# A change to a kernel

A Trainium2 kernel in raw Bass. Each change is traced through the code before it is run; then its result is given, and at the end why.

## The inputs

From the reference program:

~~~python
D_MODEL = 1024
BATCH = 1
SEQ = 512
DEPTH = 2
GRID_W = 64
CTX_LEN = 256
EPS = 1e-6
CONV_DIM = 512
CONV_WIDTH = 31
MLSTM_HEADS = 4
MLSTM_QK = 64
MLSTM_V = 128
MLSTM_CHUNK = 64
AB_SIZES = (CONV_DIM, CONV_DIM, MLSTM_HEADS * MLSTM_QK, MLSTM_HEADS * MLSTM_QK,
            MLSTM_HEADS * MLSTM_V, MLSTM_HEADS * MLSTM_V, 4 * MLSTM_HEADS)
AB_IN = sum(AB_SIZES)
AB_OUT = CONV_DIM + MLSTM_HEADS * MLSTM_V
MLA_HEADS = 16
MLA_Q_LORA = 512
MLA_KV_LORA = 256
MLA_NOPE = 64
MLA_ROPE = 32
MLA_V = 64
MLA_QK = MLA_NOPE + MLA_ROPE
MLA_IN = MLA_Q_LORA + MLA_KV_LORA + MLA_ROPE
ROPE_BASE = 10000.0
ATTN_BLOCK = 128
FFN_DIM = 2816
FFN_CONV_WIDTH = 3
DA_HEADS = 4
DA_HEAD_DIM = 64
DA_V_DIM = 2 * DA_HEAD_DIM
DA_QK = 2 * DA_HEADS * DA_HEAD_DIM
DA_WIDTH = DA_HEADS * DA_V_DIM
DIL_GROUPS = ((128, 1), (512, 4), (2048, 16))
DB_HEADS = 8
DB_HEAD_DIM = 64
DB_WIDTH = DB_HEADS * DB_HEAD_DIM
N_BRANCH = 2
FFN_HIDDEN = -(-8 * D_MODEL // (3 * 256)) * 256
Q_BLOCK = 128
def setup_inputs(seed=0):
    out = dict(first_inputs(seed))
    for name, value in second_inputs(seed + 1).items():
        if name != "x":
            out[name + "_2"] = value
    return out
def setup_inputs(seed=0):
    import zlib
    import numpy as np
    out = dict(_drawn_inputs(seed))
    spreads = {}
    factors = {'ab_ln_b': 4.162,
     'mla_q_norm': 8.0,
     'mla_q_gain': 8.0,
     'mla_k_gain': 8.0,
     'ffn_conv_b': 4.343}
    for name, (base, spread) in spreads.items():
        noise = np.random.default_rng([zlib.crc32(name.encode()), seed]).standard_normal(out[name].shape)
        drawn = base * np.exp(spread * noise) if base else spread * noise
        out[name] = jnp.asarray(drawn.astype(out[name].dtype))
    for name, factor in factors.items():
        out[name] = (out[name] * factor).astype(out[name].dtype)
    return out
~~~

## The kernel

This version passes the check below. Parts that the changes do not touch are left out, as marked.

~~~python
from contextlib import ExitStack
import concourse.bass as bass
import numpy as np
from concourse import mybir
F32 = mybir.dt.float32
F32R = mybir.dt.float32r
ACT = mybir.ActivationFunctionType
ALU = mybir.AluOpType
AX_X = mybir.AxisListType.X
P = 128
D = 1024
KD = D // P
T, C = 512, 256
TC = T + C
SLOTS = 3
# ... lines 16 to 60 left out
G_MLA = [_take(7), _take(3)]
# ... lines 62 to 94 left out
def program(nc, stream, ada, xT, cT, cond, lam, pcol, cmat, trope, brope, bmask, out):
    with ExitStack() as ctx:
# ... lines 97 to 118 left out
        with nc.sbuf_tensor("arena", [P, ARENA], F32) as arena:
# ... lines 120 to 127 left out
        bank = [pB[:, 0:512], pB[:, 512:1024], pB2[:, :]]
# ... lines 129 to 147 left out
        def col(name, i=0, parts=slice(0, P)):
            return pc[parts, _cols[name] + i:_cols[name] + i + 1]
# ... lines 150 to 165 left out
        chunk_done = sem("chunk_done")
        evac = [sem(f"evac{b}") for b in range(SLOTS)]
# ... lines 168 to 173 left out
        sq_ready, sq_used, rt_ready, rstd_ready = sem("sq_ready"), sem("sq_used"), sem("rt_ready"), sem("rstd_ready")
# ... lines 175 to 203 left out
        def pe_wait_chunk(pe, g):
            pe.wait_ge(lo_ready, v(g + 1))
            pe.wait_ge(evac[g % SLOTS], v(g // SLOTS + 1))
# ... lines 207 to 213 left out
        def wt(s, kt, c0=0, c1=P):
# ... lines 215 to 217 left out
        def rows(hi, lo, width, kt, c0, c1, base=0):
# ... lines 219 to 239 left out
        def act_hi_part(act, g):
            if not (isinstance(g, Lin) and g.a) and v(g) >= G_ALL:
                return
            s = g % SLOTS
            act.wait_ge(raw_full[s], v((g // SLOTS + 1) * 16))
            act.wait_ge(chunk_done, v(g + 1))
            act.activation(w_hi[:, s, :], w_raw[:, s, :], ACT.Copy).then_inc(hi_ready, 1)
        def done(g):
            return v(g + (1 + SLOTS))
        def ev(g):
            return evac[g % SLOTS], v(g // SLOTS + 2)
        H, B = (h_hi, h_lo), (b_hi, b_lo)
        XH, XB = (xh_hi, xh_lo), (xb_hi, xb_lo)
        ctx_bank = [pT[:, 0:C], pT[:, 512:512 + C], pO[:, 0:C]]
        def act_square(act, name, kt, src, n, ready=None):
            c = NORMS.index(name)
            base = N_BASE[c]
            if ready is not None:
                act.wait_ge(*ready)
            if base + kt >= 2:
                act.wait_ge(sq_used, base + kt - 1)
            act.activation(sq[:, kt % 2, 0:n], src(kt), ACT.Square).then_inc(sq_ready, 1)
# ... lines 262 to 303 left out
        def act_high(act, name, kt, n, width, shift, dst):
            act.wait_ge(nt_ready, N_BASE[NORMS.index(name)] + kt + 1)
            o = dst[2] + kt * width
            if shift is None:
                act.activation(dst[0][:, o:o + n], nt[:, kt % 3, 0:n], ACT.Copy).then_inc(nhi_ready, 1)
            else:
                act.activation(dst[0][:, o:o + n], nt[:, kt % 3, 0:n], ACT.Identity, bias=shift(kt)).then_inc(nhi_ready, 1)
# ... lines 311 to 346 left out
        def dve_norm(dve, name, src, n, width, gain, shift=None, dst=None):
            for kt in range(N_KT[NORMS.index(name)] + 1):
                dve_norm_tile(dve, name, kt, src, n, width, gain, shift, dst)
# ... lines 350 to 451 left out
        cq, ckv = view(0, 4, T), view(2048, 2, TC)
# ... lines 453 to 459 left out
        def pe_out(pe, g0, src, width, n, kts=KD, ready=None):
# ... lines 461 to 488 left out
        def act_out(act, g0, made=2):
            items(act, KD + 2 - made, SLOTS, lambda m: act_hi_part(act, m + (g0 + made)))
        def dve_residual(dve, g0, m, dst, n, layer, part, stream_):
            dve.wait_ge(chunk_done, done(m + g0))
            src = pO[:, :] if g0 in (G_MLAOUT, G_ABOUT[0]) and m == 0 else bank[(m + g0) % SLOTS][:, 0:n]
            dve.scalar_tensor_tensor(dst[:, m, :], src, modc(layer, part, m, stream_), dst[:, m, :],
                                     ALU.mult, ALU.add).then_inc(evac[(m + g0) % SLOTS], 1)
# ... lines 496 to 540 left out
        def act_joint_ffn(act):
            for p, (j0, nj) in enumerate(PIECES):
                g0 = g_piece(0, p)
                if p:
                    act.wait_ge(chunk_done, done(g0 - 1))
                def body(j, made=False):
# ... lines 547 to 550 left out
                    act.wait_ge(chunk_done, done(g))
                    act.wait_ge(conv_ready, v(j + 1))
                    act.activation(gpad[:, s, 1:1 + T], bank[g % SLOTS][:, 0:T], ACT.Copy)
                    act.activation(gpad_c[:, s, 1:1 + C], ctx_bank[g % SLOTS], ACT.Copy).then_inc(evac[g % SLOTS], 1)
# ... lines 555 to 558 left out
                    act.wait_ge(*ev(g + 1))
# ... lines 560 to 567 left out
        def dve_joint_ffn(dve):
            for p, (j0, nj) in enumerate(PIECES):
                g0 = g_piece(0, p)
                if p:
                    dve.wait_ge(chunk_done, done(g0 - 1))
                def body(j):
# ... lines 574 to 577 left out
                    dve.wait_ge(*ev(g))
# ... lines 579 to 587 left out
                    dve.wait_ge(chunk_done, done(g + 1))
                    dve.wait_ge(act_lo, v(j + 1))
                    dve.tensor_tensor(vbuf[:, s, :], bank[(g + 1) % SLOTS][:, 0:T], cl, ALU.mult)
                    dve.tensor_tensor(vbuf_c[:, s, :], ctx_bank[(g + 1) % SLOTS], cc, ALU.mult).then_inc(evac[(g + 1) % SLOTS], 1)
# ... lines 592 to 595 left out
                def out_body(m):
                    g = m + (g0 + 2 * nj)
                    dve.wait_ge(chunk_done, done(g))
# ... lines 599 to 601 left out
                    dve.scalar_tensor_tensor(cm_, ctx_bank[g % SLOTS], modd(0, 5, m, 1), cm_, ALU.mult, ALU.add
                                             ).then_inc(evac[g % SLOTS], 1)
# ... lines 604 to 640 left out
        def act_ffn(act, call, n, conv, post=None):
            for p, (j0, nj) in enumerate(PIECES):
                g0 = g_piece(call, p)
                if p:
                    act.wait_ge(chunk_done, done(g0 - 1))
                def body(j, made=False):
# ... lines 647 to 650 left out
                    if conv:
                        act.wait_ge(chunk_done, done(g))
                        act.wait_ge(conv_ready, v(j + (call * F_TILES + 1)))
                        act.activation(gpad[:, s, 1:1 + n], bank[g % SLOTS][:, 0:n], ACT.Copy).then_inc(evac[g % SLOTS], 1)
# ... lines 655 to 657 left out
                    else:
                        act.wait_ge(*ev(g))
                        act.activation(cbuf[:, s, 0:n], cbuf[:, s, 0:n], ACT.Silu).then_inc(gelu_ready, 1)
                        act_hi_part(act, g + 3)
                    act.wait_ge(*ev(g + 1))
# ... lines 663 to 673 left out
        def dve_ffn(dve, call, n, conv, layer, out_body, last_body, last_norm):
            for p, (j0, nj) in enumerate(PIECES):
                g0 = g_piece(call, p)
                if p:
                    dve.wait_ge(chunk_done, done(g0 - 1))
                def body(j):
# ... lines 680 to 682 left out
                    if conv:
                        w = [dcol("ffn_w", j + (layer * 3 + i) * F_TILES) for i in range(3)]
                        dve.wait_ge(*ev(g))
# ... lines 686 to 693 left out
                    else:
                        dve.wait_ge(chunk_done, done(g))
                        dve.wait_ge(act_lo, v(J + 1))
                        dve.tensor_tensor(cbuf[:, s, 0:n], bank[g % SLOTS][:, 0:n], rstd, ALU.mult).then_inc(evac[g % SLOTS], 1)
                        dve.wait_ge(gelu_ready, v(J + 1))
                    dve.wait_ge(chunk_done, done(g + 1))
                    dve.wait_ge(act_lo, v(J + 1))
                    dve.tensor_tensor(vbuf[:, s, 0:n], bank[(g + 1) % SLOTS][:, 0:n], cbuf[:, s, 0:n], ALU.mult).then_inc(evac[(g + 1) % SLOTS], 1)
# ... lines 702 to 711 left out
        def residual_body(dve, dst, n, layer, stream_):
            def body(p, g0, m):
                dve.wait_ge(chunk_done, done(m + g0))
                xm = dst[:, dyn(m, 1), :].rearrange("p a b -> p (a b)")
                dve.scalar_tensor_tensor(xm, bank[(m + g0) % SLOTS][:, 0:n], modd(layer, 5, m, stream_), xm,
                                         ALU.mult, ALU.add).then_inc(evac[(m + g0) % SLOTS], 1)
            return body
        f_whole = sem("f_whole")
        def f_body(dve, l):
            def body(p, g0, m):
                dve.wait_ge(chunk_done, done(m + g0))
                fm = f[:, dyn(m, 1), :].rearrange("p a b -> p (a b)")
                if p == 0:
                    dve.tensor_copy(fm, bank[(m + g0) % SLOTS][:, :]).then_inc(evac[(m + g0) % SLOTS], 1)
                elif p + 1 < len(PIECES):
                    dve.tensor_tensor(fm, bank[(m + g0) % SLOTS][:, :], fm, ALU.add).then_inc(evac[(m + g0) % SLOTS], 1)
                else:
                    dve.tensor_tensor(fm, bank[(m + g0) % SLOTS][:, :], fm, ALU.add).then_inc(f_whole, 1)
                    dve.wait_ge(f_whole, v(m + (l * KD + 1)))
                    dve.tensor_tensor(fm, fm, rstd, ALU.mult).then_inc(evac[(m + g0) % SLOTS], 1)
# ... lines 732 to 749 left out
        def pe_gates(pe, i):
            if i == 1:
                pe.wait_ge(*ev(G_QKVO[0]))
                pe.wait_ge(*ev(G_QKVO[1]))
# ... lines 754 to 851 left out
        def dve_taps(dve, s, a, b):
            w = NTOK[s]
            for n in range(a, b):
                pair, m = divmod(n, TAPS)
                k = TAP_ORDER[m]
                for e in range(2):
# ... lines 858 to 860 left out
                    if m == 0:
                        dve.wait_ge(*ev(G_GLU[s] + 2 * j + 1))
# ... lines 863 to 911 left out
        def dve_ln_scale(dve, s):
            c = NORMS.index(LN[s])
            dve.wait_ge(rstd_ready, c + 1)
            for kt in range(CT):
                dve.scalar_tensor_tensor(u_at(s)(kt), u_at(s)(kt), col("ln_g", kt), ln_rstd[s], ALU.mult, ALU.mult).then_inc(nt_ready, 1)
            for kt in range(CT):
                dve.wait_ge(nt_ready, N_BASE[c] + kt + 1)
                dve.tensor_scalar(u_at(s)(kt), u_at(s)(kt), col("ln_b", kt), None, ALU.add).then_inc(ln_affine, 1)
# ... lines 920 to 933 left out
        expo = [flat(attT)[:, i * TC:(i + 1) * TC] for i in range(2)] + [under[:, 0, 1024:1024 + TC]]
        hflat = [under[:, 2, 0:TC], hsum[:, :, :].rearrange("p a b -> p (a b)")]
# ... lines 936 to 1009 left out
        def pe_mlstm(pe):
            pe.wait_ge(padded, 1)
            pe.wait_ge(ncm_ready, 1)
            for i in range(10, 13):
                pe.wait_ge(*ev(G_QKVO[1] + i))
# ... lines 1015 to 1030 left out
        def pe_about_part(pe, e, kt):
            s = (G_ABOUT[0] + e) % SLOTS
            last = pe_three(pe, about_bank(e), [(wt(s, kt), rows(*H, T, kt, 0, T))], kt == 0, kt == KD - 1)
            if kt == KD - 1:
                last.then_inc(chunk_done, 1)
        def pe_about(pe):
# ... lines 1037 to 1052 left out
            for m in range(SLOTS, KD):
                pe_chunk(pe, g + m, H, T, T)
            pe_added_sums(pe, "ffn_lat", T)
        def act_bias_rows(act, q):
# ... lines 1057 to 1059 left out
            act.activation(nbig[q % 2], half_of("N", q)[:, 0:TC], ACT.Copy).then_inc(ml_nb, 1)
# ... lines 1061 to 1084 left out
        def act_head_high(act, h):
            act.wait_ge(hs_val, h + 1)
            o = CT + h
            act.activation(h_hi[:, o * T:o * T + T], hflat[h % 2][:, C:TC], ACT.Copy).then_inc(hs_hi, 1)
            act.activation(b_hi[:, o * C:o * C + C], hflat[h % 2][:, 0:C], ACT.Copy).then_inc(hs_hi, 1)
        def act_mlstm(act):
# ... lines 1091 to 1094 left out
            for m in range(STEPS):
# ... lines 1096 to 1107 left out
                if m == 7:
                    act_hi_part(act, G_ABOUT[0] + 2)
                if m == STEPS - 3:
                    act.wait_ge(mod_ready, n_ada // KD)
                    for kt in range(2):
                        act_ln_high(act, 0, kt, H, T)
            act.wait_ge(ml_pv, STEPS)
            for kt in range(2, CT):
                act_ln_high(act, 0, kt, H, T)
# ... lines 1117 to 1120 left out
            for kt in range(CT):
                act_ln_high(act, 1, kt, B, C)
# ... lines 1123 to 1139 left out
                last = dve.scalar_tensor_tensor(pk, half_of("S", m)[:, a * P:b * P], QK_M ** -0.5, pk, ALU.mult, ALU.mult)
# ... lines 1141 to 1166 left out
        def dve_head_value(dve, h):
            dve.wait_ge(hs_turned, h + 1)
            dve.scalar_tensor_tensor(hflat[h % 2], half_of("F", h)[:, 0:TC], col("head_gain", h), sig_o[:, h, :], ALU.mult, ALU.mult
                                     ).then_inc(hs_val, 1)
        def dve_head_low(dve, h):
            o = CT + h
            dve.wait_ge(hs_hi, 2 * h + 1)
            dve.tensor_tensor(h_lo[:, o * T:o * T + T], hflat[h % 2][:, C:TC], h_hi[:, o * T:o * T + T].bitcast(F32), ALU.subtract).then_inc(hs_lo, 1)
            dve.wait_ge(hs_hi, 2 * h + 2)
            dve.tensor_tensor(b_lo[:, o * C:o * C + C], hflat[h % 2][:, 0:C], b_hi[:, o * C:o * C + C].bitcast(F32), ALU.subtract).then_inc(hs_lo, 1)
        def dve_mlstm(dve, link):
            dve_bias_diag(dve, 0)
            for m in range(STEPS):
# ... lines 1180 to 1203 left out
                if m >= STEPS - 2:
                    dve_ln_low(dve, 0, m - (STEPS - 2), H, T)
            for kt in range(2, CT):
                dve_ln_low(dve, 0, kt, H, T)
# ... lines 1208 to 1212 left out
            for kt in range(CT):
                dve_ln_low(dve, 1, kt, B, C)
        SRC = ((H, T), (B, C))
        def pe_glu(pe, s, first=0):
            items(pe, 2 * CT - first, SLOTS, lambda m: pe_chunk(pe, m + G_GLU[s], *SRC[s], NTOK[s]), first)
        def pe_glu_first(pe):
            for e in range(2):
                pe_wait_chunk(pe, G_GLU[0] + e)
            for kt in range(KD):
# ... lines 1222 to 1224 left out
                for e in range(2):
                    last = pe_three(pe, bank[e][:, :], [(wt(e, kt), rows(*H, T, kt, 0, T))], kt == 0, kt == KD - 1)
# ... lines 1227 to 1229 left out
            pe_chunk(pe, G_GLU[0] + 2, H, T, T)
# ... lines 1231 to 1234 left out
        def pe_qkvo(pe, s):
            src, width = SRC[s]
            for i in range(13):
                pe_chunk(pe, G_QKVO[s] + i, src, width, NTOK[s])
                if 5 < i <= 9:
                    k = s * HEADS_M + i - 6
                    pe.wait_ge(*ev(G_QKVO[s] + i - 1))
# ... lines 1242 to 1255 left out
        def act_sigmoid(act, g):
            act.wait_ge(chunk_done, done(g))
            act.activation(sig_g[g // 2 % 3][:, 0:T], bank[g % SLOTS][:, 0:T], ACT.Sigmoid).then_inc(evac[g % SLOTS], 1)
        def act_glu_first(act):
            g = G_GLU[0]
            xct, ctx_ready = tile_of(xc, C), (ctx_in, 16)
            act.wait_ge(lam_sums, 2 * LAYERS)
            for kt in range(KD):
                act_high(act, "mix_lat", kt, T, T, lambda k: modc(0, 0, k, 0), (*H, 0))
                if kt < 4:
                    act_strip_square(act, "mix_ctx", kt, xct, C, ctx_ready)
            act_hi_part(act, g + 2)
            for kt in range(4, KD - 1):
                act_strip_square(act, "mix_ctx", kt, xct, C, ctx_ready)
            act_hi_part(act, g + 3)
# ... lines 1271 to 1273 left out
            act_hi_part(act, g + 4)
            act_sigmoid(act, g + 2)
            act_hi_part(act, g + 5)
            act_root(act, "mix_ctx", C)
            for kt in range(KD):
                act_high(act, "mix_ctx", kt, C, C, lambda k: modc(0, 0, k, 1), (*B, 0))
        def act_glu(act, s, first=0):
            n = NTOK[s]
            for j in range(first, CT):
                g = G_GLU[s] + 2 * j
                act_hi_part(act, g + 2)
                act.wait_ge(chunk_done, done(g))
                if s * CT + j >= 3:
                    gp = g - 6 if j >= 3 else G_GLU[0] + 2 * (CT + j - 3)
                    act.wait_ge(*ev(gp + 1))
                act.activation(sig_g[(s * CT + j) % 3][:, 0:n], bank[g % SLOTS][:, 0:n], ACT.Sigmoid).then_inc(evac[g % SLOTS], 1)
                act_hi_part(act, g + 3)
        def dve_glu(dve, s, first=0, last=CT):
            n = NTOK[s]
            for j in range(first, last):
# ... lines 1294 to 1298 left out
                dve.wait_ge(*ev(g))
                dve.wait_ge(chunk_done, done(g + 1))
                dve.tensor_tensor(up[s][:, j, PADW:PADW + n], bank[(g + 1) % SLOTS][:, 0:n], sig_g[(s * CT + j) % 3][:, 0:n], ALU.mult
                                  ).then_inc(evac[(g + 1) % SLOTS], 1)
        def act_qkvo(act, s):
            n, c0 = NTOK[s], SEQ0[s]
            for i in range(13):
                g = G_QKVO[s] + i
                act_hi_part(act, g + 2)
                act.wait_ge(chunk_done, done(g))
                b = bank[g % SLOTS][:, 0:n]
                if i == 0:
                    act.activation(grow[:, c0:c0 + n], b[0:40, :], ACT.Identity, bias=col("gate_row", 0, slice(0, 40))).then_inc(evac[g % SLOTS], 1)
                elif i < 5:
                    act.activation((qm if i < 3 else km)[:, (i - 1) % 2, c0:c0 + n], b, ACT.Copy).then_inc(evac[g % SLOTS], 1)
                elif i < 9:
                    if s * HEADS_M + i >= 7:
                        act.wait_ge(vm_turned, s * HEADS_M + i - 6)
                    act.activation(vfeat[(i - 5) % 2][:, 0:n], b, ACT.Copy).then_inc(evac[g % SLOTS], 1)
                else:
                    act.activation(sig_o[:, i - 9, c0:c0 + n], b, ACT.Sigmoid).then_inc(evac[g % SLOTS], 1)
# ... lines 1320 to 1338 left out
        knope, krope = view(4608, TC), hsum[:, :, :].rearrange("p a b -> p (a b)")
        k_wide = view(7424, 4, TC)
# ... lines 1341 to 1344 left out
        k_rstd = flat(attA)[:, 0:TC]
        PART = (slice(0, C), slice(C, TC))
# ... lines 1347 to 1352 left out
        def o_place(p):
            return B if p < PAIRS_A // 2 else H
# ... lines 1355 to 1366 left out
        kr_sq, kr_step, max_ready, scores_seen = sem("kr_sq"), sem("kr_step"), sem("max_ready"), sem("scores_seen")
# ... lines 1368 to 1416 left out
        def pe_chunk_used(pe, g):
            pe.sem_inc(chunk_done, 1)
            if g < G_MLAOUT - SLOTS or g % SLOTS != 2:
                pe.sem_inc(evac[g % SLOTS], 1)
        def pe_turn(pe, turn):
# ... lines 1422 to 1432 left out
            elif what == "K":
                g = g_keys(n)
                pe_wait_chunk(pe, g)
                pe_three(pe, dst, [(wt(g % SLOTS, n % 2 * 2 + kt), rows(h_hi, h_lo, TC, kt, C, TC)) for kt in range(2)]).then_inc(k_proj, 1)
            elif what == "C":
                g = g_keys(n)
                pe_three(pe, dst[:, 0:C], [(wt(g % SLOTS, n % 2 * 2 + kt), rows(h_hi, h_lo, TC, kt, 0, C)) for kt in range(2)]).then_inc(k_proj, 1)
            elif what == "V":
                g = g_keys(2 * (n // 3))
                wv = [tuple(w_[:, g % SLOTS, 512 + kt * 256:768 + kt * 256] for w_ in (w_hi, w_lo)) for kt in range(2)]
                for t in (n % 3 * 2, n % 3 * 2 + 1):
                    last = pe_three(pe, dst[:, t % 2 * 256:t % 2 * 256 + 256],
                                    [(rows(h_hi, h_lo, TC, kt, t * P, (t + 1) * P), wv[kt]) for kt in range(2)])
# ... lines 1446 to 1448 left out
                r = ROPE_A[0][0]
                part = dst if n else dst[:, 0:C]
                pe.matmul(part, ones[r, :], rope_sum[n][r, :], start=True, stop=True).then_inc(rope_summed, 1)
            elif what == "SQ":
                pe.wait_ge(q_sq, 2 * n + 2)
                for e in range(2):
                    rows_of = (const("upto")[:, QK_A - 1:QK_A], const("from")[:, ROPE:ROPE + 1])[e]
                    for t in range(TB):
# ... lines 1457 to 1463 stand in the diff
                pe.wait_ge(k_total, 2 * n + 2)
                pe.matmul(dst[:, 0:C], by_pair, hsq_k[0], start=True, stop=True).then_inc(k_sum, 1)
            elif what == "AV":
                pe.wait_ge(a_ca, 8 * n + 8)
                pe.wait_ge(a_cd, 8 * n + 8)
                pe.wait_ge(va_copied, 3 * (n // 2) + 3)
                for kt in range(6):
                    for e in range(2):
# ... lines 1472 to 1483 left out
        def pe_unit_scores(pe, u):
# ... lines 1485 to 1492 left out
            for a, b in ((0, 512), (512, TC)):
# ... lines 1494 to 1516 left out
        def pe_mla_heads(pe):
            for turn in FIRST_TURNS:
                if turn == ("Q", 0):
                    pe.wait_ge(*ev(G_MLA[1] + 1))
                    pe.wait_ge(nlo_ready, norm_done("cq"))
                if turn == ("Q", 1):
                    pe_norm(pe, "ckv_ctx", C)
                if turn == ("K", 0):
                    pe.wait_ge(nlo_ready, norm_done("ckv_lat"))
                if turn == ("C", 0):
                    pe.wait_ge(nlo_ready, norm_done("ckv_ctx"))
# ... lines 1528 to 1553 left out
        def act_unit_exp(act, u):
# ... lines 1555 to 1559 left out
            act.activation(attP[:, u % 2, :], score[u % 2][:, 0:TC], ACT.Exp, bias=anm[:, u % 4:u % 4 + 1], scale=q_col(u),
# ... lines 1561 to 1566 left out
        def act_turn(act, turn):
# ... lines 1568 to 1570 left out
            if what == "Q":
# ... lines 1572 to 1576 left out
                act.activation(qraw[n % 2][r, :], src[r, :], ACT.Copy, scale=col("q_gain", n % 2, r))
                act.activation(hsq_q[n % 2], src, ACT.Square).then_inc(q_sq, 1)
            elif what == "K":
# ... lines 1580 to 1582 left out
                act.activation(knope[:, C:TC], src, ACT.Copy, scale=col("k_gain"))
                act.activation(hsq_k[1], src, ACT.Square).then_inc(k_sq, 1)
            elif what == "C":
                act.wait_ge(k_proj, 2 * n + 2)
                act.activation(knope[:, 0:C], src[:, 0:C], ACT.Copy, scale=col("k_gain"))
# ... lines 1588 to 1596 left out
            elif what == "SK":
                act.wait_ge(k_sum, 2 * n + 1)
                act.wait_ge(k_scaled, 2 * n)
                act.activation(k_rstd[:, C:TC], src, ACT.Ln, **w).then_inc(k_ln, 1)
# ... lines 1601 to 1617 left out
        def act_rope_squares(act, part, ready):
            r = ROPE_A[0][0]
            act.wait_ge(*ready)
            act.activation(rope_sum[part][r, :], krope[r, PART[part]], ACT.Square).then_inc(kr_sq, 1)
# ... lines 1622 to 1628 left out
            r = ROWS_A[n % 2]
            act.wait_ge(k_scaled, n + 1)
            act.activation(mla_k[r, n % 2, :], k_wide[r, 2 + n % 2, :], ACT.Copy).then_inc(k_high, 1)
        def act_mla_heads(act):
            for turn in FIRST_TURNS:
                act_turn(act, turn)
                if turn == ("Q", 0):
                    act_root(act, "ckv_ctx", C)
# ... lines 1637 to 1643 stand in the diff
                if turn == ("SQ", 0):
                    act_key_high(act, 0)
            act_unit_exp(act, 0)
            act_unit_exp(act, 1)
            act_key_high(act, 1)
            act_hi_part(act, G_HEADS + 3)
            for p in range(PAIRS_A):
                n, g = 2 * p + 2, G_HEADS + 3 * (p // 2)
                for s, beside in enumerate(turns_beside(p)):
# ... lines 1653 to 1662 left out
                    if p + 1 < PAIRS_A:
# ... lines 1664 to 1667 left out
                        if p % 2 and s == 4:
                            act_hi_part(act, g + 6)
                        if p % 2 == 0 and s in (4, 6):
                            act_hi_part(act, g + (4 if s == 4 else 5))
# ... lines 1672 to 1675 left out
        def dve_unit_max(dve, u):
            p = u % 4
            dve.wait_ge(a_s, u + 1)
            dve.tensor_reduce(amx[:, p:p + 1], score[u % 2][:, 0:TC], AX_X, ALU.max).then_inc(max_ready, 1)
# ... lines 1680 to 1687 left out
        def dve_query_turn(dve, n):
# ... lines 1689 to 1694 left out
            dve.scalar_tensor_tensor(mt1[r, :], src[r2, :], col("q_gain", b, r2), sinm[r2, :], ALU.mult, ALU.mult)
            dve.scalar_tensor_tensor(qraw[b][r, :], src[r, :], col("q_gain", b, r), cosm[r, :], ALU.mult, ALU.mult).then_inc(q_step, 1)
# ... lines 1697 to 1705 left out
        def dve_key_scale(dve, n):
# ... lines 1707 to 1712 left out
            dve.wait_ge(kr_step, 7)
# ... lines 1714 to 1736 left out
            dve.tensor_tensor(o_place(p)[1][:, o], o_row, o_place(p)[0][:, o].bitcast(F32), ALU.subtract).then_inc(o_lo, 1)
        def dve_mla_const(dve):
            dve.memset(by_pair[0:64, 0:64], 1.0)
            dve.memset(by_pair[0:64, 64:P], 0.0)
            dve.memset(by_pair[64:P, 0:64], 0.0)
            dve.memset(by_pair[64:P, 64:P], 1.0).then_inc(kr_step, 1)
        def dve_rope_keys(dve):
            r, r2, kr = slice(NOPE, QK_A), slice(QK_A, P), krope
# ... lines 1745 to 1754 stand in the diff
            dve.wait_ge(kr_sq, 2)
            dve.tensor_scalar(kr[r, 0:C], kr[r, 0:C], col("k_gain", 1, r), None, ALU.mult).then_inc(kr_step, 1)
            dve.wait_ge(kr_step, 5)
            dve.tensor_copy(kr[0:ROPE, :], kr[r, :])
            dve.tensor_copy(kr[QK_A:P, :], kr[r, :]).then_inc(kr_step, 1)
            dve.wait_ge(kr_step, 6)
# ... lines 1761 to 1770 stand in the diff
            dve_key_scale(dve, 0)
            dve_key_scale(dve, 1)
            dve_key_low(dve, 0)
            dve_query_turn(dve, 2)
            dve_unit_max(dve, 0)
            dve_unit_max(dve, 1)
            dve_key_low(dve, 1)
            dve_query_rope(dve, 2)
            for p in range(PAIRS_A):
# ... lines 1780 to 1782 left out
                if p + 1 == PAIRS_A:
                    dve.wait_ge(av_scaled, PAIRS_A - 1)
                    dve.sem_inc(evac[2], 1)
# ... lines 1786 to 1814 left out
        def pe_mla_in(pe):
            lat, ctx_ = G_MLA
            chunk = lambda j: pe_chunk(pe, lat + j, H, T, T)
            ctx_chunk = lambda j: pe_chunk(pe, ctx_ + j, B, C, C)
            pe_first_chunks(pe, lat, 2, normed("mla_lat"), H, T, T)
            pe_strip_sums(pe, "mla_ctx", 0, 4, C)
            chunk(2)
            pe_strip_sums(pe, "mla_ctx", 4, KD - 1, C)
            chunk(3)
            pe_strip_end(pe, "mla_ctx", C)
            chunk(4)
            chunk(5)
            for kt in range(2):
                pe_square_sum(pe, "cq", kt, T)
            chunk(6)
# ... lines 1830 to 1838 stand in the diff
            places += [ckv[:, j, 0:C] for j in range(2)] + [krope[r, 0:C]]
            g0 = G_MLA[0]
            def evacuate(j):
                g = g0 + j
                n = T if j < 7 else C
                rows_ = r if j in (6, 9) else slice(0, P)
                if j:
                    act_hi_part(act, g + 2)
                act.wait_ge(chunk_done, done(g))
                act.activation(places[j], bank[g % SLOTS][rows_, 0:n], ACT.Copy).then_inc(evac[g % SLOTS], 1)
            def highs(name, width, shift, dst):
                for kt in range(N_KT[NORMS.index(name)]):
                    act_high(act, name, kt, C if "ctx" in name else T, width, shift, dst)
            ctx_in = ev(g_ffn_end(0))
            act.preload_act_table_set(LN_EXP)
            for kt in range(4):
                act_strip_square(act, "mla_ctx", kt, tile_of(xc, C), C, ctx_in)
            evacuate(0)
            evacuate(1)
            for kt in range(4, KD - 1):
                act_strip_square(act, "mla_ctx", kt, tile_of(xc, C), C, ctx_in)
            evacuate(2)
            act_strip_part(act, "mla_ctx", C)
            act_strip_square(act, "mla_ctx", KD - 1, tile_of(xc, C), C, ctx_in)
            evacuate(3)
            act_hi_part(act, g0 + 6)
            act_root(act, "mla_ctx", C)
            highs("mla_ctx", C, lambda kt: modc(1, 0, kt, 1), (*B, 0))
            act.wait_ge(chunk_done, done(g0 + 4))
            act.activation(places[4], bank[(g0 + 4) % SLOTS][:, 0:T], ACT.Copy).then_inc(evac[(g0 + 4) % SLOTS], 1)
            for kt in range(2):
                act_square(act, "cq", kt, tile_of(cq), T)
            evacuate(5)
# ... lines 1872 to 1889 stand in the diff
                dve.wait_ge(chunk_done, done(g0 + m))
                if m >= 3:
                    dve.wait_ge(perm_b, m - 2)
                dve.scalar_tensor_tensor(nt[:, m % 3, :], bank[(g0 + m) % SLOTS][:, 0:T], modc(1, 5, m, 0), x[:, m, :], ALU.mult, ALU.add
                                         ).then_inc(evac[(g0 + m) % SLOTS], 1)
            return body
        def act_permute(act, g0):
            act.preload_act_table_set(LN_EXP)
            for m in range(KD):
                act_hi_part(act, g0 + 2 + m)
                if m == KD - 1:
                    act_hi_part(act, g0 + KD + 2)
                act.wait_ge(*ev(g0 + m))
                act.activation(x[:, m, :].rearrange("p (q j t) -> p q j t", q=TB, j=4),
                               nt[:, m % 3, :].rearrange("p (q t j) -> p q j t", q=TB, j=4), ACT.Copy).then_inc(perm_b, 1)
                act_added_square(act, "mixpre0", m, tile_of(x), T, (perm_b, m + 1))
# ... lines 1906 to 1963 left out
        def pe_products(pe, l, a, b):
            for pos in range(a, b):
# ... lines 1966 to 1970 left out
                (wh, wl), (hh, hl) = wt(s, kt), rows(*H, T, kt, 0, T)
# ... lines 1972 to 2027 left out
        def pe_weighted(pe, l, u, t):
            n, par = (l * TURNS + u) * TB + t, u % 2
            first, cnt = turn_chunks(u)
            if t == 0:
                for k in range(first + 2 * cnt // 3, first + cnt):
                    pe.wait_ge(*ev(G_DIFF[l] + k))
# ... lines 2034 to 2066 left out
        def pe_pairs(pe, l):
            g = G_DIFF[l]
            pe_first_chunks(pe, g, 2, normed(f"mixpre{l}"), H, T, T)
# ... lines 2070 to 2090 left out
        def act_chunk(act, l, k):
            g = G_DIFF[l] + k
            s = g % SLOTS
            act.wait_ge(chunk_done, done(g))
            if values_in([k]) and l * N_VS + V_NO[k]:
                act.wait_ge(v_turned, l * N_VS + V_NO[k])
            if k >= PAIR_CHUNKS:
                act.activation(sg[k - PAIR_CHUNKS], bank[s][:, :], ACT.Copy).then_inc(evac[s], 1)
# ... lines 2099 to 2117 left out
            act_hi_part(act, g + SLOTS)
        def act_values(act, l, k):
# ... lines 2120 to 2124 left out
            act.activation(vt[u % 2][:, kind(k)[1], :, :], bank[s][:, :].rearrange("p (a b) -> p a b", b=P), ACT.Copy).then_inc(evac[s], 1)
# ... lines 2126 to 2195 left out
        def dve_rope(dve, link, l, k):
# ... lines 2197 to 2203 left out
            dve.tensor_tensor(to, bank[s][:, :], cos2, ALU.mult).then_inc(evac[s], 1)
            dve.tensor_tensor(qsw[r % 2], qsw[r % 2], sin2, ALU.mult).then_inc(rope_step, 1)
            dve.wait_ge(rope_step, r + 1)
            dve.wait_ge(*ev(G_DIFF[l] + k))
# ... lines 2208 to 2262 left out
        def dve_value(dve, l, u):
            dve.wait_ge(o_turned, KD + l * TURNS + u + 1)
            if diff(u):
                dve.tensor_scalar(of, pO[:, :], col("subln", l), 1.0 - lambda_init(l), ALU.mult, ALU.mult).then_inc(o_val, 1)
# ... lines 2267 to 2320 left out
        def pe_merge(pe, l):
            pe.wait_ge(o_lo, KD + (l + 1) * TURNS)
            for m in range(KD):
# ... lines 2324 to 2326 left out
                pe_three(pe, bank[s][:, :], [(wt(s, kt), rows(*B, T, kt, 0, T)) for kt in range(4)])
                pe_three(pe, second(m), [(wt(s, kt), rows(*B, T, kt, 0, T)) for kt in range(4, 8)]).then_inc(chunk_done, 1)
                if m + 2 < KD:
                    for c in range(2):
                        pe_chunk(pe, g_gate(l, m + 2) + c, H, T, T)
# ... lines 2332 to 2334 left out
        def act_merge(act, l):
            for k in range(EARLY):
                act.wait_ge(*ev(G_MERGE[l] + k))
                act.activation(sg[k], sg[k], ACT.Sigmoid).then_inc(gates_ready, 1)
            for m in range(KD - 2):
                act.wait_ge(chunk_done, done(g_both(l, m)))
                act_hi_part(act, g_both(l, m) + SLOTS)
                for c in range(2):
                    g = g_gate(l, m + 2) + c
                    act.wait_ge(chunk_done, done(g))
                    act.wait_ge(*ev(g_both(l, m)))
                    act.activation(sg[m % 2 * 2 + c], bank[g % SLOTS][:, :], ACT.Sigmoid).then_inc(evac[g % SLOTS], 1)
                    act_hi_part(act, g + SLOTS)
            for m in range(KD):
                if m >= KD - 2:
                    act.wait_ge(chunk_done, done(g_both(l, m)))
                    act_hi_part(act, g_both(l, m) + SLOTS)
# ... lines 2352 to 2356 left out
        def dve_merge(dve, l):
            for m in range(KD):
                g = g_both(l, m)
                s = g % SLOTS
                dve.wait_ge(chunk_done, done(g))
# ... lines 2362 to 2365 left out
                else:
                    dve.wait_ge(*ev(g_gate(l, m) + 1))
                dve.tensor_tensor(tm[:, 0, :], bank[s][:, :], sg[m % 2 * 2], ALU.mult)
                dve.tensor_tensor(tm[:, 1, :], second(m), sg[m % 2 * 2 + 1], ALU.mult).then_inc(evac[s], 1)
                dve.wait_ge(*ev(g))
# ... lines 2371 to 2379 left out
        def dve_wout(dve, l):
            def body(m):
                dve.wait_ge(chunk_done, done(m + G_OUT[l]))
                dve.tensor_copy(f[:, dyn(m, 1), :].rearrange("p a b -> p (a b)"), bank[(m + G_OUT[l]) % SLOTS][:, :]).then_inc(evac[(m + G_OUT[l]) % SLOTS], 1)
# ... lines 2384 to 2386 left out
        def dve_post(dve, name, l, gain, before):
            c = NORMS.index(name)
            dve.wait_ge(rstd_ready, c + 1)
            for kt in range(KD + 1):
                if kt < KD:
                    if kt >= 3:
                        dve.wait_ge(x_ready, before * KD + kt - 2)
                    dve.scalar_tensor_tensor(nt[:, kt % 3, :], f[:, kt, :], col(gain, l * KD + kt), rstd, ALU.mult, ALU.mult
# ... lines 2395 to 2399 left out
        def dve_post_split(dve, l):
# ... lines 2401 to 2403 left out
            for kt in range(KD + 2):
                if kt < KD:
                    if kt >= 3:
                        dve.wait_ge(x_ready, 2 * l * KD + kt - 2)
                    dve.scalar_tensor_tensor(nt[:, kt % 3, :], f[:, kt, :], col("mix_post", l * KD + kt), rstd, ALU.mult, ALU.mult
# ... lines 2409 to 2413 left out
                if kt >= 2:
# ... lines 2415 to 2417 left out
                    dve.scalar_tensor_tensor(h_lo[:, o], x[:, k, :], col("ffn_pre", l * KD + k), h_hi[:, o].bitcast(F32),
                                             ALU.mult, ALU.subtract).then_inc(nlo_ready, 1)
        def act_scaled(act, l):
            name = f"ffnpre{l}"
            act.preload_act_table_set(LN_EXP)
            act.wait_ge(chunk_done, done(G_OUT[l] + KD - 1))
            for kt in range(KD):
                act.wait_ge(x_ready, 2 * l * KD + kt + 1)
                act.activation(h_hi[:, kt * T:kt * T + T], x[:, kt, :], ACT.Identity, scale=col("ffn_pre", l * KD + kt)).then_inc(nhi_ready, 1)
                if kt == KD - 1:
                    act_strip_part(act, name, T)
                act_strip_square(act, name, kt, tile_of(x), T, (x_ready, 2 * l * KD + kt + 1))
            act_root(act, name, T)
        def tile_of(t_, n=T):
            return lambda kt: t_[:, kt, 0:n]
        def gains(name, l):
            return lambda kt: col(name, l * KD + kt)
# ... lines 2435 to 2437 left out
        def _(sp):
# ... lines 2439 to 2452 left out
            sp.wait_ge(chunk_done, done(G_QKVO[0] + 12))
# ... lines 2454 to 2505 left out
        def _(pe):
# ... lines 2507 to 2521 left out
            pe_out_sums(pe, G_ABOUT[1], B, C, C, KD, None, "ffn_ctx")
# ... lines 2523 to 2527 left out
            for l in range(LAYERS):
# ... lines 2529 to 2532 left out
                pe_out_sums(pe, G_OUT[l], H, T, T, KD, lambda kt: (m_lo, l * KD + kt + 1), f"mixpost{l}")
                pe_ffn(pe, 2 + l, f"ffnpre{l}", T, T, f"ffnpost{l}")
        @block.scalar
        def _(act):
# ... lines 2537 to 2539 left out
            act_hi_part(act, 0)
            act_hi_part(act, 1)
            xt, xct = tile_of(x), tile_of(xc, C)
# ... lines 2543 to 2551 left out
            for m in range(KD):
                if m:
                    act_hi_part(act, G_ABOUT[1] + 2 + m)
                act_high(act, "ffn_lat", m, T, T, lambda kt: modc(0, 3, kt, 0), (*H, 0))
                if m == KD - 1:
                    act_strip_part(act, "ffn_ctx", C)
                act_strip_square(act, "ffn_ctx", m, xct, C, ev(G_ABOUT[1] + m))
            act_hi_part(act, G_FFN[0] + 2)
# ... lines 2560 to 2564 left out
            act_norm(act, "mla_lat", xt, T, T, None, lambda kt: modc(1, 0, kt, 0), (*H, 0), done(g_ffn_end(0)), squares=False)
# ... lines 2566 to 2571 left out
            act_norm(act, "mla_ffn", xt, T, T, None, lambda kt: modc(1, 3, kt, 0), (*H, 0),
                     done(G_MLAOUT + KD - 1), squares=False)
# ... lines 2574 to 2577 left out
            ft = tile_of(f)
            for l in range(LAYERS):
                act_norm(act, f"mixpre{l}", xt, T, T, None, None, (*H, 0), done(G_DIFF[l] - 1),
# ... lines 2581 to 2589 left out
        def _(dve):
            for b in range(SLOTS):
                dve.sem_inc(evac[b], 1)
# ... lines 2593 to 2609 left out
            xt, xct = tile_of(x), tile_of(xc, C)
# ... lines 2611 to 2616 left out
            dve_norm(dve, "mix_lat", xt, T, T, mods(0, 1, 0), mods(0, 0, 0), (*H, 0))
            dve_glu(dve, 0, 0, 1)
            dve_norm(dve, "mix_ctx", xct, C, C, mods(0, 1, 1), mods(0, 0, 1), (*B, 0))
# ... lines 2620 to 2626 left out
            for m in range(KD + 1):
                dve_norm_tile(dve, "ffn_lat", m, xt, T, T, mods(0, 4, 0), mods(0, 3, 0), (*H, 0))
                if m < KD:
                    dve_residual(dve, G_ABOUT[1], m, xc, C, 0, 2, 1)
            dve_norm(dve, "ffn_ctx", xct, C, C, mods(0, 4, 1), mods(0, 3, 1), (*XH, 0))
            dve.memset(gpad_c[:, :, 0:1], 0.0)
            dve.memset(gpad_c[:, :, C + 1:C + 2], 0.0)
            pad_gates(T, 2)
            dve_joint_ffn(dve)
# ... lines 2636 to 2644 stand in the diff
            dve_norm(dve, "mla_ffn", xt, T, T, mods(1, 4, 0), mods(1, 3, 0), (*H, 0))
            pad_gates(T, 3)
            dve_ffn(dve, 1, T, True, 1, residual_body(dve, x, T, 1, 0), permuted_body(dve), "mixpre0")
            dve.wait_ge(lam_exp, 1)
            for l in range(LAYERS):
                nl = neg_lam[:, l:l + 1]
                link(dve, dve.tensor_tensor(nl, lam_s[:, 2 * l + 1:2 * l + 2], lam_s[:, 2 * l:2 * l + 1], ALU.subtract))
                link(dve, dve.tensor_scalar(nl, nl, lambda_init(l), None, ALU.subtract))
            dve.wait_ge(rope_in, 32 + 48)
            for l in range(LAYERS):
                dve_norm(dve, f"mixpre{l}", xt, T, T, gains("mix_pre", l), None, (*H, 0))
# ... lines 2656 to 2732 left out
def feature_columns(a):
# ... lines 2734 to 2740 left out
    for n, k in (("conv_b", "ab_conv_b"), ("ln_g", "ab_ln_g"), ("ln_b", "ab_ln_b"), ("head_gain", "ab_head_gain"),
                 ("q_norm", "mla_q_norm"), ("kv_norm", "mla_kv_norm")):
# ... lines 2743 to 2816 left out
~~~

## The check

Each version is built for the chip and then run in the instruction-level simulator with its race detector on. The run must end, and the outputs must be finite and agree with the reference within bounds. A version can fail by a data race, a semaphore race, a deadlock, NaN or inf, wrong values, a read of memory that it has not written, or a refusal by the build. The simulator fills memory that was never written with NaN and refuses most reads of bytes that still belong to an earlier tile.

## Change 1, to the kernel above

~~~diff
--- before.py
+++ after.py
@@ -1457,7 +1457,7 @@
                         last = pe.matmul(dst[:, e * TB + t:e * TB + t + 1], hsq_q[e][:, t * P:(t + 1) * P], rows_of, start=True, stop=True)
                 last.then_inc(q_sum, 1)
             elif what == "SK":
-                pe.wait_ge(kr_step, 4)
+                pe.wait_ge(kr_step, 1)
                 pe.wait_ge(k_total, 2 * n + 1)
                 pe.matmul(dst, by_pair, hsq_k[1], start=True, stop=True).then_inc(k_sum, 1)
             elif what == "SC":
@@ -1637,7 +1637,6 @@
                 if turn == ("Q", 1):
                     for kt in range(2):
                         act_high(act, "ckv_ctx", kt, C, TC, None, (*H, 0))
-                    act_rope_squares(act, 0, ev(G_MLA[1] + 2))
                 if turn == ("C", 0):
                     act_query_high(act, 0)
                     act_query_high(act, 1)
@@ -1745,10 +1744,10 @@
             gain = col("k_gain", 1, slice(NOPE, P))
             dve.wait_ge(kr_sq, 1)
             dve.tensor_scalar(kr[NOPE:P, C:TC], kr[NOPE:P, C:TC], gain, None, ALU.mult).then_inc(kr_step, 1)
-            dve.wait_ge(kr_step, 1)
+            dve.wait_ge(kr_step, 2)
             dve.tensor_tensor(mt1[r, :], kr[r2, C:TC], sinm[r2, :], ALU.mult)
             dve.tensor_tensor(kr[r, C:TC], kr[r, C:TC], cosm[r, :], ALU.mult).then_inc(kr_step, 1)
-            dve.wait_ge(kr_step, 2)
+            dve.wait_ge(kr_step, 3)
             dve.tensor_tensor(kr[r, C:TC], kr[r, C:TC], mt1[r, :], ALU.add).then_inc(kr_step, 1)
         def dve_rope_context(dve):
             r, kr = slice(NOPE, QK_A), krope
@@ -1761,10 +1760,11 @@
             dve.memset(kr[r, :], 0.0).then_inc(kr_step, 1)
         def dve_mla_heads(dve):
             dve_query_turn(dve, 0)
+            dve_norm(dve, "ckv_ctx", tile_of(ckv, C), C, TC, lambda kt: col("kv_norm", kt), None, (*H, 0))
             dve_query_rope(dve, 0)
             dve_query_turn(dve, 1)
             dve_query_rope(dve, 1)
-            dve_norm(dve, "ckv_ctx", tile_of(ckv, C), C, TC, lambda kt: col("kv_norm", kt), None, (*H, 0))
+            dve_rope_keys(dve)
             dve_rope_context(dve)
             dve_query_low(dve, 0)
             dve_query_low(dve, 1)
@@ -1830,9 +1830,10 @@
             for kt in range(2, 4):
                 pe_square_sum(pe, "cq", kt, T)
             pe.wait_ge(nlo_ready, norm_done("mla_ctx"))
-            for j in range(3):
-                ctx_chunk(j)
+            ctx_chunk(0)
+            ctx_chunk(1)
             pe_norm(pe, "ckv_lat", T)
+            ctx_chunk(2)
         def act_mla_in(act):
             r = slice(NOPE, P)
             places = [cq[:, j, :] for j in range(4)] + [ckv[:, j, C:TC] for j in range(2)] + [krope[r, C:TC]]
@@ -1872,18 +1873,26 @@
             for kt in range(2, 4):
                 act_square(act, "cq", kt, tile_of(cq), T)
             evacuate(6)
+            act_hi_part(act, g0 + 9)
             act_rope_squares(act, 1, ev(g0 + 6))
             act_root(act, "cq", T)
-            highs("cq", T, None, (*B, KD * C))
-            evacuate(7)
             for kt in range(2):
                 act_square(act, "ckv_lat", kt, lambda k: ckv[:, k, C:TC], T)
-            evacuate(8)
-            evacuate(9)
+            for kt in range(4):
+                act_high(act, "cq", kt, T, T, None, (*B, KD * C))
+                if kt == 1:
+                    act_hi_part(act, g0 + 10)
             act_root(act, "ckv_lat", T)
+            for j in (7, 8):
+                act.wait_ge(chunk_done, done(g0 + j))
+                act.activation(places[j], bank[(g0 + j) % SLOTS][:, 0:C], ACT.Copy).then_inc(evac[(g0 + j) % SLOTS], 1)
             for kt in range(2):
-                act_square(act, "ckv_ctx", kt, tile_of(ckv, C), C)
+                act_square(act, "ckv_ctx", kt, lambda k: ckv[:, k, 0:C], C, ev(g0 + 7 + kt))
             highs("ckv_lat", TC, None, (*H, C))
+            act_hi_part(act, g0 + 11)
+            act.wait_ge(chunk_done, done(g0 + 9))
+            act.activation(places[9], bank[(g0 + 9) % SLOTS][r, 0:C], ACT.Copy).then_inc(evac[(g0 + 9) % SLOTS], 1)
+            act_rope_squares(act, 0, ev(g0 + 9))
             act_hi_part(act, G_HEADS + 2)
         def permuted_body(dve):
             def body(g0, m):
@@ -2636,9 +2645,8 @@
             dve_norm(dve, "mla_lat", xt, T, T, mods(1, 1, 0), mods(1, 0, 0), (*H, 0))
             dve_norm(dve, "mla_ctx", xct, C, C, mods(1, 1, 1), mods(1, 0, 1), (*B, 0))
             dve_norm(dve, "cq", tile_of(cq), T, T, lambda kt: col("q_norm", kt), None, (*B, KD * C))
+            dve_mla_const(dve)
             dve.wait_ge(rope_in, 32)
-            dve_rope_keys(dve)
-            dve_mla_const(dve)
             dve_norm(dve, "ckv_lat", lambda kt: ckv[:, kt, C:TC], T, TC, lambda kt: col("kv_norm", kt), None, (*H, C))
             dve_mla_heads(dve)
             dve_out_residual(dve, G_MLAOUT, x, T, 1, 2, 0, "mla_ffn")
~~~

### Trace

1. Hunks in order.
 - SK wait: `kr_step` threshold 4 becomes 1.
 - `act_mla_heads`: `act_rope_squares(act, 0, ...)` after Q1 is removed.
 - `dve_rope_keys`: waits move from 1, 2 to 2, 3.
 - `dve_mla_heads`: the `ckv_ctx` norm moves between `dve_query_turn(0)` and `dve_query_rope(0)`; `dve_rope_keys` is called after `dve_query_rope(1)`.
 - `pe_mla_in`: `pe_norm("ckv_lat")` moves before context chunk 2.
 - `act_mla_in`: evacuations of chunks 7 to 9, squares, highs and weight high parts are reordered; rope squares 0 are placed last.
 - Main DVE body: `dve_mla_const` runs before the `rope_in` wait, and `dve_rope_keys` goes.

2. `kr_step` by hand. DVE now increments in `dve_mla_const` (1), the gain in `dve_rope_keys` (2), the `cosm` product (3) and the add (4). The context gain gives 5, the copies 6, the memset 7. The waits are 2 before reading the gained rows, 3 before the add, then the unchanged 5, 6 and 7. Each names the producer just before it. SK needs `by_pair`, whose last memset is increment 1, and `hsq_k[1]`, covered by `k_total`. All increments come from DVE, so no wait can be met by a different one. Closed.

3. `kr_sq`. Part 1 is squared first (1), then part 0 (2). `dve_rope_keys` overwrites columns C:TC after 1; `dve_rope_context` overwrites 0:C after 2. Part 0 reads `krope[r,0:C]` after `ev(g0 + 9)`, the evacuation that writes it. The order of parts is unchanged. `rope_sum`'s placement is left out; its part 0 is written earlier than before.

4. Weight high parts. `evacuate(6)` makes g0+8. Then come g0+9, g0+10 (at cq kt 1), g0+11 and `G_HEADS + 2`. With 7+3 chunks, if the heads follow directly, that last is g0+12, and each chunk is converted once in order. `act_hi_part(g)` waits `chunk_done` v(g+1), which is completion of chunk g-3: for g0+9 chunk 6, for g0+10 chunk 7, for g0+11 chunk 8, for g0+12 chunk 9.

5. Can these waits cycle with PE? PE runs chunk 6, the cq sums, the `mla_ctx` wait, chunks 7 and 8, the `ckv_lat` norm, chunk 9. Chunk 7 needs the evacuation of 4, chunk 8 that of 5, chunk 9 that of 6; all three ACT copies precede the new block. Highs for 7 and 8 were made at `evacuate(5)` and `evacuate(6)`; 9's high comes next. PE's norm needs ckv_lat squares, which ACT issues before the cq highs. ACT's g0+11 needs chunk 8, already before the norm on PE. ACT's copy of 9 needs chunk 9, whose input weight g0+9 is ready. No cycle.

6. Evacuation counts. Chunks 7, 8 and 9 increment `evac` once each, in that order, as before. `ev(g0 + 7 + kt)` names g0+7 for `ckv[:,0,0:C]` and g0+8 for `ckv[:,1,0:C]`. Matches `places[7]` and `places[8]`.

7. Do the ckv_lat squares read copies not yet landed? They take no `ready`, and chunks 4 and 5 wrote the bytes. `act_rope_squares(act, 1, ev(g0 + 6))` waits on a later ACT copy's completion. The Trainium skill's PSUM page makes the ScalarE queue strict FIFO and says engine-attached updates fire on completion, so copies 4 and 5 are behind that increment.

8. The `sq` ring and the sum bank. Order stays cq, ckv_lat, ckv_ctx on both ACT and PE. `act_square` waits `sq_used` base+kt-1, so ckv_ctx kt 0 needs ckv_lat kt 0 consumed; PE's norm does that without needing chunk 9. ckv_lat squares come after `act_root("cq")` on ACT, so `sq_ready` for them also follows the root's read of the sum.

9. `rstd`. `act_root("ckv_lat")` follows all four cq highs, each waiting `nt_ready`, so DVE has finished with the cq value. `act_root("ckv_ctx")` stays after Q0 and after both ckv_lat highs. Closed by those `nt_ready` waits.

10. DVE blocked in the moved ckv_ctx norm: it needs `rstd_ready` from the root after ACT's Q0, then ACT highs after ACT's Q1. PE runs its norm before Q1. Does Q1 need anything DVE does later? `query_rope(0)` works after `query_turn(0)`, whose last instruction increments `q_step` and already holds the PSUM reads. DVE's work for Q1 follows the ACT turn's input, PE's Q1. The ACT and PE waits of Q turns are left out; the printed lines show no dependence on rope 0. `mt1` lives across the norm; the norm is shown using `nt`, and their addresses are left out.

11. `mt1` in `dve_rope_keys` is rewritten after `dve_query_rope(1)`, in DVE order; later readers wait on `kr_step` 3. `sinm` and `cosm` still follow the `rope_in` wait.

12. Does PE lose cover for evacuation 9? Formerly ckv_ctx squares followed copy 9, so `pe_norm("ckv_ctx")` at Q1 implied it. Now they precede it. Q0 waits `ev(G_MLA[1] + 1)`, chunk 8, and formerly ran with copy 9 uncovered too, since the ckv_lat squares preceded copies 8 and 9. So Q0 does not use chunk 9's bank. From C0 on, `nlo_ready` for ckv_ctx follows ACT work after copy 9. Only Q1 and some turns before C0 can be exposed, if their `dst` is chunk 9's bank.

13. Which bank is that? `pe_glu_first` uses `bank[e]` for G_GLU[0]+e, so that start is 0 mod 3. If the groups are contiguous with 58 chunks and then 44+8·pieces, three pieces give g0 ≡ 0, chunk 8 in `pB2` and chunk 9 in `pB[:, 0:512]`. The explicit wait on chunk 8 and the later `sem_inc(evac[2])` fit `pB2` as a turn place, while the two-bank `pB` suits 768-column scores that come after C0. The `dst` table is left out, so this stays unproved.

14. H and B regions: ckv_lat highs write H while chunk 9 reads B columns 0 to KD*C; cq highs write B from KD*C. Disjoint.

15. Weighing: semaphore counts, rings and weight slots all close. The riskiest new access is Q1's PSUM target beside the later copy of chunk 9, apparently closed by Q1 not using `pB`'s first bank; hidden aliases of `mt1` and `rope_sum` are next. No printed line leads to a failure, so the forecast is a pass.

Verdict before the run: it passes the check (chance of passing: 75 in 100).

### Result

The version passed the check. It also gave the right result on a Trainium2 chip.

## Why change 1 passed

A near version failed with a data race:

~~~text
RaceCondition: Single-core race (core 0)
READ(arena) without proper synchronization with prior op WRITE(arena) which is Activation instruction #620, but this READ is only synchronized with Activation instructions through #618.
Prior Instruction I-18026 : ACT Activation wait:S[chunk_done]>=137 out=[dt.float32@arena_set+2048:[[13300, 128], [1, 256]]] in=[dt.float32@pB_set+512:[[1024, 128], [1, 256]], 0, 1, 0] func=ActivationFunctionType.Copy  update:S[evac1]++1
[cut]
~~~

From that version to this one:

~~~diff
--- before.py
+++ after.py
@@ -1888,5 +1888,5 @@
                 act.activation(places[j], bank[(g0 + j) % SLOTS][:, 0:C], ACT.Copy).then_inc(evac[(g0 + j) % SLOTS], 1)
             for kt in range(2):
-                act_square(act, "ckv_ctx", kt, lambda k: ckv[:, k, 0:C], C)
+                act_square(act, "ckv_ctx", kt, lambda k: ckv[:, k, 0:C], C, ev(g0 + 7 + kt))
             highs("ckv_lat", TC, None, (*H, C))
             act_hi_part(act, g0 + 11)
~~~

The change moves the copies of chunks `g0 + 7` and `g0 + 8` behind `act_root(act, "ckv_lat", T)`, directly before the `ckv_ctx` squares that read their bytes. Those squares now carry `ev(g0 + 7 + kt)`, so each waits for its own copy's `evac` increment.

The near version lacked that argument. Its message names the write: `arena_set+2048`, 256 columns, from `pB_set+512`, updating `evac1`. That is `places[7]`, `ckv[:, 0, 0:C]`. With `v` taken as identity, `chunk_done` >= 137 gives chunk 133, so `g0` is 126 and 133 % 3 is 1. The message does not name the reader. The one line that differs adds a wait to the `ckv_ctx` squares alone, and the kt 0 square is the one that reads these bytes, so it is the reader; for it only the older `sq_used` wait remained, and that reaches no copy issued after the root. The kt 1 pair has the same shape.

The rule comes from the message together with the one-line repair: the checker wants a wait or an explicit drain between a write and a later read on the same engine, here ScalarE. The Trainium skill's VectorE page reports stale same-engine reads, including a ScalarE accumulator result used as the next `scale`. This exact pair on the chip without the wait is not run.

In the kernel before the change, copies 7 and 8 preceded the root, whose semaphore steps (`rt_ready`, lines left out) likely covered them. The ckv_lat squares after copy 7 covered it too.

The trace in hindsight. Step 6 holds the decisive line, recounted right: `ev(g0 + 7 + kt)` names `places[7]` and `places[8]`. It checks only the index, and never says that the wait is what orders a square behind a copy on the same engine. Step 15 instead ranks "Q1's PSUM target" as the riskiest access, so the near fault was passed by.



Step 13 was a conditional guess. The message supports it: chunk 133 in bank 1 puts chunk 9, number 135, in bank 0, `pB[:, 0:512]`. Steps 3, 10, 11 and 12 lean on left-out placements or waits. The pass shows no race there in the simulator, but prints none of those lines.

To carry over. When a copy is moved behind the root or other semaphore steps that used to separate it from a same-engine reader, check that the reader now comes behind a wait, directly or through another engine that waited and then incremented, on that copy's own increment or on that of a later copy or other compute instruction of that engine, or follows an explicit drain; queue order did not satisfy the checker here.
